# A change to a kernel

A Trainium2 kernel in raw Bass. Each change is traced through the code before it is run; then its result is given, and at the end why.

## The inputs

From the reference program:

~~~python
D_MODEL = 1024
BATCH = 1
SEQ = 256
DEPTH = 2
N_MEM = 256
HEAD_DIM = 64
ROPE_THETA = 500000.0
ROPE_FRACTION = 4
RMS_EPS = 1e-6
NEG_INF = -1e30
TINY = 1e-20
DSA_HEADS = 8
DSA_IDX_HEADS = 8
DSA_IDX_DIM = 32
DSA_TOPK = 256
DSA_QBLOCK = 128
MOBA_HEADS = 8
MOBA_BLOCK = 256
MOBA_TOPK = 3
MOBA_QBLOCK = 32
NSA_HEADS = 16
NSA_GROUPS = 4
NSA_CMP_LEN = 32
NSA_CMP_STRIDE = 16
NSA_SEL_LEN = 64
NSA_SEL_TOPK = 16
NSA_WINDOW = 512
NSA_QBLOCK = 32
NSA_FORCE = 1e4
MEM_HEADS = 4
MEM_HEAD_DIM = 128
D_FF = ((8 * D_MODEL + 3 * 256 - 1) // (3 * 256)) * 256
AB_SIZES = (DSA_HEADS * HEAD_DIM, HEAD_DIM, HEAD_DIM, DSA_IDX_HEADS * DSA_IDX_DIM, DSA_IDX_DIM, DSA_IDX_HEADS, MOBA_HEADS * HEAD_DIM, MOBA_HEADS * HEAD_DIM, MOBA_HEADS * HEAD_DIM)
AB_WIDTH = sum(AB_SIZES)
AB_MIX_WIDTH = (DSA_HEADS + MOBA_HEADS) * HEAD_DIM
C_SIZES = (NSA_HEADS * HEAD_DIM,) + (NSA_GROUPS * HEAD_DIM,) * 6 + (NSA_HEADS * 3,)
C_WIDTH = sum(C_SIZES)
C_MIX_WIDTH = NSA_HEADS * HEAD_DIM
def setup_inputs(seed=0):
    out = dict(first_inputs(seed))
    for name, value in second_inputs(seed + 1).items():
        if name != "x":
            out[name + "_2"] = value
    return out
def setup_inputs(seed=0):
    import zlib
    import numpy as np
    out = dict(_drawn_inputs(seed))
    spreads = {}
    factors = {'norm_mem': 8.0,
     'norm_mem_src': 7.384,
     'dsa_q_norm': 8.0,
     'dsa_k_norm': 8.0,
     'moba_q_norm': 8.0,
     'moba_k_norm': 8.0,
     'nsa_q_norm': 8.0,
     'nsa_kcmp_norm': 8.0,
     'nsa_ksel_norm': 8.0,
     'nsa_kwin_norm': 8.0,
     'nsa_cmp_pos_k': 7.731,
     'mem_q_norm': 8.0,
     'mem_k_norm': 8.0,
     'gm_ln_b_2': 20.39,
     'mla_q_norm_g_2': 8.0,
     'mla_kv_norm_g_2': 4.918,
     'hg_norm_g_2': 23.431,
     'ffn_norm_g_2': 3.654,
     'gm_ln_g_2': 8.0,
     'gm_b_s_2': 2.682,
     'ff_conv_b_2': 8.0}
    for name, (base, spread) in spreads.items():
        noise = np.random.default_rng([zlib.crc32(name.encode()), seed]).standard_normal(out[name].shape)
        drawn = base * np.exp(spread * noise) if base else spread * noise
        out[name] = jnp.asarray(drawn.astype(out[name].dtype))
    for name, factor in factors.items():
        out[name] = (out[name] * factor).astype(out[name].dtype)
    return out
~~~

## The kernel

This version passes the check below. Parts that the changes do not touch are left out, as marked.

~~~python
from contextlib import ExitStack
import numpy as np
import concourse.bass as bass
from concourse import mybir
F32 = mybir.dt.float32
I32 = mybir.dt.int32
ALU = mybir.AluOpType
ACT = mybir.ActivationFunctionType
AX_X = mybir.AxisListType.X
P = 128
TOK = 256
TT = TOK // P
D = 1024
DK = D // P
# ... lines 15 to 26 left out
FT = FF // P
GM_INNER, GM_GROUPS = 2048, 8
# ... lines 29 to 43 left out
def make_plan():
# ... lines 45 to 54 left out
    for i in range(LAYERS2):
        if i % 3 == 0:
            plan += [Linear(f"gm_v{i}", "V", DK, 16, "act"), Linear(f"gm_u{i}", "S", DK, 16, "act"),
                     Linear(f"gm_out{i}", "S", 16, DK, "dve")]
# ... lines 59 to 70 left out
    tile = group = pairs = 0
    freed = {"dve": 0, "act": 0}
    who, used, counts = [], [], [0, 0]
    for lin in plan:
        lin.tile0, lin.g0 = tile, group
# ... lines 76 to 84 left out
        if lin.kind == "S":
# ... lines 86 to 89 left out
            elif lin.name.startswith("gm_u"):
# ... lines 91 to 102 left out
            if lin.name.startswith("gm_out"):
                lin.ktiles = [(0, 4), (4, 3), (7, 1)]
            lin.pairs, lin.at = [], {}
            lin.pair0 = counts[grows]
            at = tile
            for kind, ns in lin.units:
                for n in ns:
                    lin.at[n] = group + len(places)
                    if kind != "pair":
                        places.append([(group + len(places)) % 2])
                        direct = lin.name == "hg_f" or lin.name.startswith("gm_u") or lin.name.startswith("up") and n == 0
                        engines.append("act" if direct else "dve")
                if kind == "pair":
                    lin.pairs.append((ns, at, group + len(places)))
                    places.append(PAIRS[pairs % 2])
                    engines.append("dve")
                    pairs += 1
                at += lin.K * len(ns)
            counts[grows] += len(lin.pairs)
        lin.groups = len(places)
# ... lines 123 to 128 left out
    last, waits = {}, []
# ... lines 130 to 146 left out
PLAN, FREER, TILES, USED, BANK_WAITS = make_plan()
# ... lines 148 to 177 left out
NORM_NSA = (NSA_HEADS + 2 * NSA_GROUPS) * HD
ROWS, NROWS = offsets([("ab", NORM_AB), ("nsa", NORM_NSA), ("kcmp", HD), ("memq0", MEM_DIM), ("memk0", MEM_DIM),
                       ("memq1", MEM_DIM), ("memk1", MEM_DIM), ("mla", MLA_QR + MLA_KVR)])
CONST, NCONST = offsets([("ones", P), ("ident", P), ("freq", 44), ("causal", TT * TOK), ("cmpmask", TT * 16),
                         ("cmpvalid", TT), ("levels", 8 * P), ("tri", P)])
CONST_EARLY = CONST["causal"][0]
GMROW = 2 * GM_INNER + GM_GROUPS * P
AB_IQ, AB_IK, AB_IW, AB_AV, AB_K, AB_Q, AB_BQ, AB_BK, AB_BV = 0, 256, 288, 384, 448, 512, 1024, 1536, 2048
AB_V = 2560
NS_KC, NS_VC, NS_Q, NS_KS, NS_KW, NS_VS, NS_VW, NS_G = 0, 256, 512, 1536, 1792, 2048, 2304, 2560
AB_PARTS = ((AB_K, 9), (AB_BQ, 8), (AB_BK, 8))
NS_PARTS = ((NS_Q, 8), (NS_Q + 512, 8), (NS_KS, 8))
HID, TM, QT = 0, 5632, 11008
QRT, KT, KWT, OT, PB, PT, MEMS = QT + 2048, QT + 4096, QT + 6144, QT + 7168, QT + 9216, QT + 10752, QT + 11776
ARENA = MEMS + 2 * DK * TOK
def build(nc, stream, adaw_d, crow_d, xin, memin, cols_d, rows_d, gmrows_d, gmws_d, cmpw_d, consts_d, pos_d, out_d):
    with ExitStack() as ctx:
        def sb(name, shape, dt=F32):
            return ctx.enter_context(nc.sbuf_tensor(name, shape, dt))
        ring = sb("ring", [P, RING * SLAB * P])
        x = sb("x", [P, DK, TOK])
        h = sb("h", [P, DK, TOK])
        cols = sb("cols", [P, NCOLS])
        cst = sb("cst", [P, NCONST])
        rowt = sb("rowt", [P, NORM_AB])
        arena = sb("arena", [P, ARENA])
        rstd = sb("rstd", [P, 2, TOK])
        mod = sb("mod", [P, LAYERS2, ADA_T])
        fin = sb("fin", [P, 2, 2 * DK])
        crow = sb("crow", [P, D])
        adat = sb("adat", [P, ADA_RING, D])
        rope = sb("rope", [P, 2, TT, 44])
        posi = sb("posi", [P, 2 * TT], I32)
        stat = sb("stat", [P, 7, 56])
        att_s = sb("att_s", [P, 3, 3, 2])
        pair01 = ctx.enter_context(nc.psum_tensor("pair01", [P, 2, 512], F32))
        singles = [ctx.enter_context(nc.psum_tensor(f"bank{i}", [P, 512], F32)) for i in (2, 3, 4)]
        pair56 = ctx.enter_context(nc.psum_tensor("pair56", [P, 2, 512], F32))
        bank7 = ctx.enter_context(nc.psum_tensor("bank7", [P, 512], F32))
        banks = [pair01[:, 0, :], pair01[:, 1, :], *singles, pair56[:, 0, :], pair56[:, 1, :], bank7]
        spair = (pair56, pair01)
        SUMB, SB, TB = 4, (5, 6), (7, 3)
        OB = (4, 2)
        LATE = (2, 3)
        GM_MB = (2, 4)
        sems = {}
        def sem(name):
            if name not in sems:
                sems[name] = ctx.enter_context(nc.semaphore(name))
            return sems[name]
        def view(at, *shape):
            n = int(np.prod(shape))
            v = arena[:, at:at + n]
            names = "abcde"[:len(shape)]
            if len(shape) > 1:
                v = v.rearrange(f"p ({' '.join(names)}) -> p {' '.join(names)}", **dict(zip(names[:-1], shape)))
            return v
        def col(name, i=0, n=1):
            at = COLS[name][0] + i
            return cols[:, at:at + n]
        def const(name):
            at, n = CONST[name]
            return cst[:, at:at + n]
        ident, ones = const("ident"), const("ones")
        causal = const("causal").rearrange("p (t k) -> p t k", t=TT)
        cmpmask = const("cmpmask").rearrange("p (t k) -> p t k", t=TT)
        levels = const("levels").rearrange("p (l s) -> p l s", l=8)
        hid = view(HID, FT, TOK)
        tm = view(TM, TT, 2688)
        qT, qrT, kT, kwT = view(QT, 8, TOK), view(QRT, 8, TOK), view(KT, 8, TOK), view(KWT, 4, TOK)
        oT = view(OT, 8, TOK)
        pb = view(PB, 3, 2, TOK)
        pT = view(PT, 2, 4, P)
        rtmp = view(QT, 4, TT, 44)
        memT, mT = view(MEMS, DK, TOK), view(MEMS + DK * TOK, DK, TOK)
        upW = view(TM + 1280, 2, 4, DK // 2, P)
        downW = [[view(TM + 1024 + m * FT // 2 * P, FT // 2, P) for m in range(3)] + [view(at, FT // 2, P)]
                 for at in (QT, MEMS)]
        upT = (view(QT, 4, DK // 2, P), view(MEMS, 4, DK // 2, P))
        downT = view(QT + 6144, 4, FT // 2, P)
        low, high = view(QT + 2048, 2, 8, P), view(MEMS + 2048, 2, 8, P)
        panelW = (view(QT + 6144, 4, DK, P), view(HID, 4, DK, P))
        wide = view(MEMS + 2048, 8, TOK)
        gm_uW, gm_outW = view(QT + 6144, 2, 4, DK // 2, P), [view(QT + 6144 + DK * P * m, DK, P) for m in range(4)]
        gm_outT = view(QT, 4, DK, P)
        gm_junk = (view(HID + 4096, 1024), view(TM + 4096, 1024))
        gm_t2 = view(HID + 4096, 2, 2 * TT, P)
        selmask = view(HID, TT, TOK)
        score = view(HID + 512, TT, TOK)
        relu = view(HID + 2112, 3, 4, TOK)
        top8 = view(HID + 1536, TT, 8)
        w1k, w1v = view(HID, CMP_LEN, HD), view(HID + 2048, CMP_LEN, HD)
        w2 = view(HID + 4096, 2, HD)
        h1 = view(HID + 4224, 2, NSA_GROUPS, N_CMP)
        kcmp_tm = view(HID + 4352, 2, HD)
        kcmpT = view(HID + 4480, NSA_GROUPS * N_CMP)
        vcmp = view(HID + 4544, NSA_GROUPS, HD)
        blk = view(PB, 2, 2, CMP_LEN, N_CMP)
        gm_v = view(TM, TT, GM_INNER)
        gm_u = view(HID, GM_INNER // P, TOK)
        gm_lng, gm_lnb = view(QT, GM_INNER), view(QT + 2048, GM_INNER)
        gm_bs = view(QT + 4096, GM_GROUPS, P)
        gm_ws = view(QT + 5120, GM_GROUPS, P)
        cqT, ckvT = view(HID, 2, TOK), view(HID + 512, TOK)
        krT = view(KWT, TOK)
        ybuf = view(TM, 4, TOK)
        hg_q, hg_k, hg_b, hg_e = (view(2048 * i, 8, TOK) for i in range(4))
        hg_Q, hg_K, hg_g = (view(2048 * i, 8, TOK) for i in range(4, 7))
        hg_e2 = view(20352, 8, TOK)
        hg_Q2, hg_K2 = view(22528, 8, TOK), view(24576, 8, TOK)
        hg_es, hg_Qs, hg_Ks = (hg_e, hg_e2), (hg_Q, hg_Q2), (hg_K, hg_K2)
        hg_v = view(2048 * 7, TT, 1024)
        hg_W, hg_T, hg_E = view(2048 * 6, 2, 4, DK // 2, P), view(20352, 4, DK // 2, P), view(22528, 2, 8, P)
        hg_a = view(2048 * 8, 3, HG_HEADS, P)
        HGB = (5, 6, 7, 4)
        hg_lb = view(2048 * 8 + 3584, 8, DK)
        hg_o, hg_o2 = view(2048 * 2, TT, 1024), view(2048 * 3, TT, 1024)
        HG_OB, HG_TB = (3, 2, 5, 6), (7, 4)
        units = []
        def add_units(tag, pairs, make):
            first = len(units)
            for pair in range(pairs):
                for qt in range(TT):
                    units.append(make(pair, qt))
            return first, len(units)
        def dsa_unit(pair, qt):
            nk = P * (qt + 1)
            return dict(qt=qt, nk=nk, scale=HD ** -0.5, mask=selmask[:, qt, 0:nk], gate=None, dv=HD,
                        s=[[(qT[HD * e:HD * e + HD, pair, qt * P:qt * P + P], kT[HD * e:HD * e + HD, 0, 0:nk])]
                           for e in range(2)],
                        v=[[tm[:, kt, AB_V:AB_V + HD] for kt in range(qt + 1)]] * 2,
                        out=oT[:, pair, qt * P:qt * P + P], add=False)
        def moba_unit(pair, qt):
            nk = P * (qt + 1)
            return dict(qt=qt, nk=nk, scale=HD ** -0.5, mask=causal[:, qt, 0:nk], gate=None, dv=HD,
                        s=[[(qT[HD * e:HD * e + HD, 4 + pair, qt * P:qt * P + P],
                             kT[HD * e:HD * e + HD, 1 + pair, 0:nk])] for e in range(2)],
                        v=[[tm[:, kt, AB_BV + HD * (2 * pair + e):AB_BV + HD * (2 * pair + e + 1)]
                            for kt in range(qt + 1)] for e in range(2)],
                        out=oT[:, 4 + pair, qt * P:qt * P + P], add=False)
        def nsa_units(kind):
            def make(pair, qt):
                g = pair // 2
                gate = [stat[:, 5 + qt, 3 * (2 * pair + e) + kind:3 * (2 * pair + e) + kind + 1] for e in range(2)]
                if kind == 0:
                    return dict(qt=qt, nk=N_CMP, scale=HD ** -0.5, mask=cmpmask[:, qt, 0:N_CMP], gate=gate, dv=HD,
                                s=[[(qT[HD * e:HD * e + HD, pair, qt * P:qt * P + P],
                                     kcmpT[HD * e:HD * e + HD, g * N_CMP:g * N_CMP + N_CMP])] for e in range(2)],
                                v=[[vcmp[0:N_CMP, g, :]]] * 2, out=oT[:, pair, qt * P:qt * P + P], add=False)
                nk = P * (qt + 1)
                keys, v0 = (kT, NS_VS) if kind == 1 else (kwT, NS_VW)
                return dict(qt=qt, nk=nk, scale=HD ** -0.5, mask=causal[:, qt, 0:nk], gate=gate, dv=HD,
                            s=[[(qrT[HD * e:HD * e + HD, pair, qt * P:qt * P + P],
                                 keys[HD * e:HD * e + HD, g, 0:nk])] for e in range(2)],
                            v=[[tm[:, kt, v0 + HD * g:v0 + HD * g + HD] for kt in range(qt + 1)]] * 2,
                            out=oT[:, pair, qt * P:qt * P + P], add=True)
            return make
        def mem_unit(pair, qt):
            return dict(qt=qt, nk=TOK, scale=MEM_DIM ** -0.5, mask=None, gate=None, dv=MEM_DIM,
                        s=[[(qT[:, 2 * pair + e, qt * P:qt * P + P], kT[:, 2 * pair + e, :])] for e in range(2)],
                        v=[[tm[:, kt, 512 + MEM_DIM * (2 * pair + e):512 + MEM_DIM * (2 * pair + e + 1)]
                            for kt in range(TT)] for e in range(2)],
                        out=oT[:, 2 * pair:2 * pair + 2, qt * P:qt * P + P], add=False)
        def mla_unit(pair, qt):
            nk = P * (qt + 1)
            s = []
            for e in range(2):
# ... lines 345 to 356 left out
        U_MLA = add_units("mla", 4, mla_unit)
        def pair_jobs(c0, n, dst, d0):
            out = []
            for i in range(0, n, 2):
                m = min(2, n - i)
                out.append(dict(srcs=[tm[:, t, c0 + P * (i + j):c0 + P * (i + j + 1)] for j in range(m)
                                      for t in range(TT)], dst=dst[:, d0 + i:d0 + i + m, :]))
            return out
        turn_sets, n_turn = {}, [0]
        def add_turns(name, jobs):
            turn_sets[name] = (n_turn[0], jobs)
            n_turn[0] += len(jobs)
        dupk = view(HID + 1600, TT, 2 * HD)
        dupi = view(HID + 1856, TT, 4 * IDX_DIM)
        dupn = view(OT, TT, 8, 2 * HD)
        dupr = view(HID + 768, TT, 2 * HD)
        add_turns("idx", [dict(srcs=[tm[:, t, AB_IQ + P * j:AB_IQ + P * j + P] for j in range(2) for t in range(TT)],
                               dst=qrT[:, 0:2, :]),
                          dict(srcs=[dupi[:, t, :] for t in range(TT)], dst=qrT[:, 2:3, :])])
        add_turns("ab0", pair_jobs(AB_Q, 4, qT, 0) + [dict(srcs=[dupk[:, t, :] for t in range(TT)], dst=kT[:, 0:1, :])])
        add_turns("ab1", pair_jobs(AB_BQ, 4, qT, 4))
        add_turns("ab2", pair_jobs(AB_BK, 4, kT, 1))
        for i in range(2):
            add_turns(f"memk{i}", pair_jobs(0, 4, kT, 0))
            add_turns(f"memq{i}", pair_jobs(1024, 4, qT, 0))
            if i == 0:
                add_turns("nsa_c", pair_jobs(NS_KC, 4, qrT, 0))
                add_turns("nsa_q", pair_jobs(NS_Q, 8, qT, 0))
                add_turns("nsa_k", [dict(srcs=[dupn[:, t, g + j, :] for j in range(2) for t in range(TT)],
                                         dst=(kT if g < 4 else kwT)[:, g % 4:g % 4 + 2, :]) for g in range(0, 8, 2)])
                add_turns("nsa_qr", pair_jobs(NS_Q, 8, qrT, 0))
        add_turns("mla_q", pair_jobs(0, 2, view(HID, 3, TOK), 0))
        add_turns("mla_kv", [dict(srcs=[tm[:, t, 256:384] for t in range(TT)], dst=view(HID, 3, TOK)[:, 2:3, :])])
        add_turns("mla_kr", [dict(srcs=[dupr[:, t, :] for t in range(TT)], dst=krT.unsqueeze(1))])
        add_turns("mla_qr", pair_jobs(512, 4, qrT, 0))
        NORMS = {}
        for name in (["mix0", "mem", "mem0", "ffn0", "mix1", "mem1", "ffn1"]
                     + [f"{n}2_{i}" for i in range(LAYERS2) for n in ("mix", "ffn")] + ["final"]):
            NORMS[name] = len(NORMS)
        H_DONE, n_h = {}, 0
        for name in NORMS:
            if name != "mem":
                H_DONE[name] = n_h
                n_h += TT * DK
        SHIFTED = {}
        for i in range(LAYERS2):
            for n in ("mix", "ffn"):
                SHIFTED[f"{n}2_{i}"] = len(SHIFTED)
        WHOLE = ("mix0", "mem")
        ROOTS, SQUARES, ADDED, TAILS = {}, {}, {}, {}
        n_root = n_square = n_added = n_tail = 0
        for name in NORMS:
            ROOTS[name], SQUARES[name], ADDED[name], TAILS[name] = n_root, n_square, n_added, n_tail
            n_root += 1 if name in WHOLE else TT
            n_square += DK if name in WHOLE else DK + TAIL
            n_added += 0 if name in WHOLE else DK - TAIL - 1 + TT
            n_tail += 0 if name in WHOLE else TAIL
        SOURCE = {"mem0": "ab_out", "ffn0": "memo0", "mix1": "down0", "mem1": "nsa_out", "ffn1": "memo1",
                  "mix2_0": "down1", "final": f"cdown{LAYERS2 - 1}"}
        for i in range(LAYERS2):
            SOURCE[f"ffn2_{i}"] = (f"gm_out{i}", "mla_o", "hg_o")[i % 3]
            if i:
                SOURCE[f"mix2_{i}"] = f"cdown{i - 1}"
        HALF_FREED = {}
        for name, source in SOURCE.items():
            lin = PLAN[source]
            for n in range(TAIL):
                HALF_FREED[FREER[lin.g0 + lin.groups - TAIL + n][1]] = TAILS[name] + n + 1
        MOVING_SUMS, n_sums = {}, 0
        for lin in PLAN.values():
            if lin.kind == "V":
                MOVING_SUMS[lin.name] = n_sums
                n_sums += 1
            if lin.kind == "S" and not lin.name.startswith("gm_u") and lin.name != "hg_q":
                MOVING_SUMS[lin.name] = n_sums
                n_sums += len(lin.ktiles)
        DOWN_GROUP = [lin.g0 + p + 1 for lin in PLAN.values() if lin.kind == "S" and not lin.grows
                      for p in range(len(lin.pairs))]
        UP_PAIRS = [(t, g, lin.name) for lin in PLAN.values() if lin.kind == "S" and lin.grows
                    for _, t, g in lin.pairs]
# ... lines 437 to 444 stand in the diff
                FIRST[g] = len(FIRST) + 1
        hg_first = [0] + [2 + 4 * lv for lv in range(9)]
        block = ctx.enter_context(nc.Block())
        @block.gpsimd
        def _(pool):
            def rows(n, name, at):
                o, w = ROWS[name]
                pool.dma_start(rowt[:, at:at + w], rows_d[:, o:o + w]).then_inc(sem("rows_in"), 16)
                return at + w
            def ada_tiles(first, last):
                for n in range(first, last):
                    if n >= ADA_RING:
                        pool.wait_ge(sem("ada_done"), n - ADA_RING + 1)
                    pool.dma_start(adat[:, n % ADA_RING, :], adaw_d[n]).then_inc(sem(f"ada_in{n % ADA_RING}"), 16)
            def gm_rows(j):
                pool.wait_ge(sem("gm_free"), 1 + j)
                pool.dma_start(view(QT, GMROW), gmrows_d[j]).then_inc(sem("gm_in"), 16)
                pool.dma_start(gm_ws, gmws_d[j]).then_inc(sem("gm_in"), 16)
            pool.wait_ge(sem("slab_in1"), 16)
            pool.dma_start(crow[:, :], crow_d).then_inc(sem("crow_in"), 16)
            rows(0, "ab", 0)
            pool.wait_ge(sem("rows_in"), 16)
            pool.wait_ge(sem("rows_used0"), 1)
            rows(2, "memk0", rows(1, "memq0", 0))
            pool.wait_ge(sem("rows_in"), 48)
            pool.wait_ge(sem("rows_used1"), 1)
            rows(4, "kcmp", rows(3, "nsa", 0))
            pool.wait_ge(sem("rows_in"), 80)
            ada_tiles(0, ADA_T // 2 + ADA_RING)
            pool.wait_ge(sem("hid_free"), 1)
            pool.dma_start(view(HID, 2 * CMP_LEN * HD + 2 * HD), cmpw_d).then_inc(sem("cmpw_in"), 16)
            pool.wait_ge(sem("cmpw_in"), 16)
            pool.wait_ge(sem("rows_used2"), 1)
            rows(6, "memk1", rows(5, "memq1", 0))
            pool.wait_ge(sem("rows_in"), 112)
            pool.wait_ge(sem("rows_used3"), 1)
            rows(7, "mla", 0)
            pool.wait_ge(sem("rows_in"), 128)
            gm_rows(0)
            ada_tiles(ADA_T // 2 + ADA_RING, 3 * ADA_T + ADA_RING)
            pool.wait_ge(sem("h_done"), H_DONE["mix2_2"] + TT * DK)
            nc.gpsimd.memset(view(2048 * 4, 4096), 0.0)
            nc.gpsimd.memset(hg_K2[:, :, :], 0.0)
            nc.gpsimd.memset(hg_a[:, 0:2, :, :], 0.0).then_inc(sem("hg_zero"), 1)
            pool.wait_ge(sem("freed_dve"), FREER[PLAN["hg_q"].g0 + PLAN["hg_q"].groups - 1][1])
            nc.gpsimd.memset(hg_Q2[:, :, :], 0.0).then_inc(sem("hg_zero"), 1)
            ada_tiles(3 * ADA_T + ADA_RING, 3 * ADA_T + 3 * ADA_RING)
            gm_rows(1)
            ada_tiles(3 * ADA_T + 3 * ADA_RING, LAYERS2 * ADA_T)
            pool.wait_ge(sem("gm_in"), 64)
        @block.tensor
        def _(pe):
            seen, released = [0], [0]
            def mm(out, lhsT, rhs, start, stop):
                return nc.tensor.matmul(out, lhsT, rhs, start=start, stop=stop)
            def tile(t, n=1):
                d = t // SLAB
                while seen[0] <= d:
                    pe.wait_ge(sem(f"slab_in{seen[0] % RING}"), 16 * (seen[0] // RING + 1))
                    seen[0] += 1
                at = t % (RING * SLAB) * P
                return ring[:, at:at + n * P]
            def release(ins, free, t):
                n = t // SLAB - released[0]
                if n > 0 and free:
                    ins.then_inc(sem("slab_used"), n)
                    released[0] += n
            def bank_free(g):
                for engine, n in BANK_WAITS[g].items():
                    if engine == "dve" and n in HALF_FREED:
                        pe.wait_ge(sem("x_half"), HALF_FREED[n])
                    else:
                        pe.wait_ge(sem("freed_" + engine), n)
            def linear(name, moving, ready=None, after=None, norm=None, head=0):
                lin = PLAN[name]
                t, g = lin.tile0, lin.g0
                tail = TAIL if norm is not None else 0
                def whole(n):
                    bank_free(g + n)
                    for k in range(lin.K):
# ... lines 525 to 614 left out
            def seven(name, moving, sums, ready, sums_done, norm=None, after=None):
# ... lines 616 to 634 left out
                def pair(p, t, g):
                    q = lin.pair0 + p
# ... lines 637 to 649 left out
                            pe.wait_ge(sem("up_summed"), q + 1)
                        else:
                            pe.wait_ge(sem("down_summed"), 4 * q + (m + 1 if p == 0 else 4))
# ... lines 653 to 839 left out
            def down(name, norm):
                def ready(at, k, half):
                    if name in ("down0", "down1"):
# ... lines 843 to 881 left out
            def body():
# ... lines 883 to 974 left out
                for i in range(LAYERS2):
                    hin = (lambda k: h[:, k, :])
                    if i % 3 == 0:
# ... lines 978 to 993 left out
                        seven(f"gm_u{i}", hin, upT[1], lambda at, k, half: None, MOVING_SUMS[f"gm_v{i}"] + 1,
                              None, mixes)
                        seven(f"gm_out{i}", lambda k: gm_u[:, k, :], gm_outT,
                              lambda at, k, half: pe.wait_ge(sem("gm_mixed"), GM_GROUPS * n3 + k // 2 + 1),
                              MOVING_SUMS[f"gm_out{i}"] + 3, f"ffn2_{i}")
# ... lines 999 to 1118 left out
        def _(act):
# ... lines 1120 to 1221 left out
            def conv(i):
                lin = PLAN[f"cup{i}"]
                paired = {ns[0]: g for ns, _, g in lin.pairs}
                tapped = sum(len(PLAN[f"cup{j}"].pairs) for j in range(i))
# ... lines 1226 to 1264 left out
            def body():
# ... lines 1266 to 1330 left out
                for i in range(LAYERS2):
                    if i % 3 == 0:
# ... lines 1333 to 1358 left out
                        lin = PLAN[f"gm_u{i}"]
                        deviations(0)
                        p = 0
                        for kind, ns in lin.units:
                            g = lin.at[ns[0]] if kind == "one" else lin.pairs[p][2]
                            if kind == "one":
                                act.wait_ge(sem("mm_done"), g + 1)
                                nc.scalar.activation(gm_u[:, ns[0], :], banks[USED[g][0]][:, 0:TOK], gelu
                                                     ).then_inc(sem("freed_act"), 1)
                            else:
# ... lines 1369 to 1371 left out
                                nc.scalar.activation(gm_u[:, ns[0]:ns[0] + 2, :].rearrange("p a t -> p (a t)"),
# ... lines 1373 to 1405 left out
                    else:
# ... lines 1407 to 1414 left out
                        for p, (ns, _, g) in enumerate(lin.pairs):
# ... lines 1416 to 1424 left out
                        for p, (_, _, g) in enumerate(PLAN["hg_q"].pairs):
# ... lines 1426 to 1463 left out
        def _(dve):
# ... lines 1465 to 1484 left out
            def residual(name, norm, gain, gate=None, between=None, ebuf=None, between_halves=None):
# ... lines 1486 to 1499 left out
                for p in range(len(lin.pairs) if lin.kind == "S" else 0):
                    for r in range(4):
                        if p + 1 < len(lin.pairs):
                            down_weights(name)
# ... lines 1504 to 1574 left out
                four_sums(base, DK // 2, up_own(q)).then_inc(sem("up_summed"), 1)
# ... lines 1576 to 1580 left out
            def down_weights(name):
                lin = PLAN[name]
                q, r = divmod(down_sums[0], 4)
                down_sums[0] += 1
                if q >= lin.pair0 + len(lin.pairs):
                    raise ValueError(name)
                if q:
                    dve.wait_ge(sem("down_read" if r < 3 else "mm_done"), 3 * (q - 1) + r + 1 if r < 3 else DOWN_GROUP[q - 1])
                if r >= 2:
                    dve.wait_ge(sem("down_summed"), 4 * q + r + 1 - 2 + (r == 3))
                base = lin.pairs[q - lin.pair0][1]
                weight_sum(base, lin.K // 2, down_own(name), (0, 2, 1, 3)[r]).then_inc(sem("down_summed"), 1)
# ... lines 1593 to 1701 left out
            def up_tiles(i, early=None):
# ... lines 1703 to 1735 left out
                for _ in range(4):
                    down_weights(f"down{i}")
            def conv(i):
                lin = PLAN[f"cup{i}"]
                paired = {ns[0]: g for ns, _, g in lin.pairs}
                tapped = sum(len(PLAN[f"cup{j}"].pairs) for j in range(i))
# ... lines 1742 to 1785 left out
                for _ in range(4):
                    down_weights(f"cdown{i}")
# ... lines 1788 to 1858 left out
            def body():
# ... lines 1860 to 2008 left out
                residual("down0", "mix1", col("norm_mix1", 0, DK), None, ada_tiles((2, 1, 1, 2, 1, 1, 2, 2, 1)), low)
# ... lines 2010 to 2087 left out
                for i in range(LAYERS2):
                    gate, gain = fin[:, 0, 0:DK], fin[:, 1, DK:2 * DK]
                    modulation(i, 1)
                    if i % 3 == 0:
                        n3 = i // 3
                        lin = PLAN[f"gm_v{i}"]
                        units_done = len(lin.panels) * n3
                        def panel_weights(u):
                            four_sums(lin.panels[u][0], DK, [panelW[u % 2][:, m] for m in range(4)]
                                      ).then_inc(sem("panel_summed"), 1)
                        def panel_out(u, g):
                            dve.wait_ge(sem("first_copied"), FIRST[g])
                            dve.wait_ge(sem("panel_mid"), units_done + u + 1)
                            dve.wait_ge(sem("gm_gelu"), 2 * (units_done + u))
                            second = pair56[:, :, :].rearrange("p b (s q) -> p (b s) q", q=TOK)[:, 1:3, :]
                            middle, last = (banks[b].rearrange("p (s q) -> p s q", q=TOK) for b in (7, 3))
                            link(V.tensor_tensor(wide[:, 0:5:4, :], second, wide[:, 7:8, :].broadcast_to([P, 2, TOK]),
                                                 ALU.add))
                            link(V.tensor_tensor(wide[:, 5:7, :], middle, wide[:, 4:5, :].broadcast_to([P, 2, TOK]),
                                                 ALU.add))
                            V.tensor_tensor(wide[:, 3, :], middle[:, 0, :], wide[:, 6, :], ALU.add
                                            ).then_inc(sem("panel_read"), 1)
                            dve.wait_ge(sem("mm_done"), g + 1)
                            V.tensor_tensor(wide[:, 1:3, :], last, wide[:, 5:7, :], ALU.add
                                            ).then_inc(sem("freed_dve"), 1)
                        dve.wait_ge(sem("h_done"), H_DONE[f"mix2_{i}"] + TT * DK)
                        moving_sums(h, upT[1], 0, DK // 2)
                        panel_weights(0)
                        dve.wait_ge(sem("gm_in"), 32 * (1 + n3))
                        link(V.tensor_tensor(gm_ws, gm_ws, const("tri").unsqueeze(1).broadcast_to(
                            [P, GM_GROUPS, P]), ALU.mult))
                        panel_weights(1)
                        for u, (_, g) in enumerate(lin.panels):
                            panel_out(u, g)
                            if u == 0:
                                panel_weights(2)
                        dve.wait_ge(sem("freed_act"), FREER[lin.g0 + TT - 1][1])
                        dve.wait_ge(sem("gm_gelu"), 2 * (units_done + len(lin.panels)))
                        total, mean, var, inv = (stat[:, 4, TT * j:TT * j + TT] for j in range(4))
                        link(V.tensor_reduce(total, stat[:, 3, 0:8].rearrange("p (t q) -> p t q", t=TT), AX_X, ALU.add))
                        V.tensor_scalar(mean, total, -1.0 / GM_INNER, None, ALU.mult).then_inc(sem("gm_mean"), 1)
                        up_weights()
                        up_weights()
                        dve.wait_ge(sem("gm_sq"), 4 * (1 + n3))
                        V.tensor_reduce(var, stat[:, 3, 8:12].rearrange("p (t q) -> p t q", t=TT), AX_X, ALU.add
                                        ).then_inc(sem("gm_var"), 1)
                        dve.wait_ge(sem("gm_root"), 1 + n3)
                        link(V.reciprocal(inv, var))
                        for t in range(TT):
                            link(V.scalar_tensor_tensor(gm_v[:, t, :], gm_v[:, t, :], mean[:, t:t + 1], gm_lng,
                                                        ALU.add, ALU.mult))
                            ins = V.scalar_tensor_tensor(gm_v[:, t, :], gm_v[:, t, :], inv[:, t:t + 1], gm_lnb,
                                                         ALU.mult, ALU.add)
                        ins.then_inc(sem("gm_v_normed"), 1)
                        lin = PLAN[f"gm_u{i}"]
                        def mixed(m):
                            j = GM_GROUPS * n3 + m
                            dve.wait_ge(sem("gm_mix"), j + 1)
                            if m >= 2:
                                dve.wait_ge(sem("gm_mixed"), j - 1)
                            s = banks[GM_MB[m % 2]][:, :].rearrange("p (a t) -> p a t", t=P)
                            V.tensor_tensor(gm_t2[:, m % 2], s, gm_bs[:, m, :].unsqueeze(1).broadcast_to(
                                [P, 2 * TT, P]), ALU.add).then_inc(sem("gm_mix_read"), 1)
                        def gated(m):
                            j = GM_GROUPS * n3 + m
                            dve.wait_ge(sem("gm_mix_read"), j + 1)
                            if 2 * m in GM_PAIRED:
                                dve.wait_ge(sem("gm_gated"), len(lin.pairs) * n3 + GM_PAIRED.index(2 * m) + 1)
                            else:
                                dve.wait_ge(sem("freed_act"), FREER[lin.at[2 * m + 1]][1])
                            u = gm_u[:, 2 * m:2 * m + 2, :].rearrange("p f (c t) -> p (f c) t", c=TT)
                            V.tensor_tensor(u, u, gm_t2[:, m % 2], ALU.mult).then_inc(sem("gm_mixed"), 1)
                        def mixed_sums(b):
                            j, w = PLAN[f"gm_out{i}"].ktiles[b]
                            dve.wait_ge(sem("gm_mixed"), GM_GROUPS * n3 + j + w)
                            moving_sums(gm_u, gm_outT, j, w)
                        for p, (_, _, g) in enumerate(lin.pairs):
                            if p >= 2:
                                dve.wait_ge(sem("gm_gated"), len(lin.pairs) * n3 + p - 1)
                            combined(g, high[:, p % 2]).then_inc(sem("freed_dve"), 1)
                            for m in ((0,), (1,), (2, 3), (4, 5), (6,))[p]:
                                mixed(m)
# ... lines 2170 to 2180 stand in the diff
                        down_weights(f"gm_out{i}")
                        residual(f"gm_out{i}", f"ffn2_{i}", gain, gate, None, high)
                    elif i % 3 == 1:
                        sums = stat[:, 1, 0:2 * TT]
                        sq = view(HID + 1024, TT, 384)
                        dve.wait_ge(sem("rows_in"), 16 * 8)
                        for w, (name, a, b) in enumerate((("mla_q", 0, MLA_QR), ("mla_kv", MLA_QR, 384))):
                            lin = PLAN[name]
                            for t in range(TT):
                                dve.wait_ge(sem("mm_done"), lin.g0 + t + 1)
                                V.tensor_copy(tm[:, t, a:a + 256], banks[(lin.g0 + t) % 2][:, 0:256]
                                              ).then_inc(sem("freed_dve"), 1)
                                dve.wait_ge(sem("freed_dve"), FREER[lin.g0 + t][1])
                                s = sums[:, 2 * w + t:2 * w + t + 1]
                                link(V.tensor_tensor(sq[:, t, a:b], tm[:, t, a:b], tm[:, t, a:b], ALU.mult))
                                link(V.tensor_reduce(s, sq[:, t, a:b], AX_X, ALU.add))
                                V.tensor_scalar(s, s, 1.0 / (b - a), None, ALU.mult).then_inc(sem("mla_sums"), 1)
                                if w and t == 0:
                                    rotate_at(0, tm[:, 0, 384:448], 1, MLA_ROPE, MLA_ROPE, 12, view(PB, 1024))
                                dve.wait_ge(sem("mla_root"), 2 * w + t + 1)
                                link(V.reciprocal(s, s))
                                ins = V.scalar_tensor_tensor(tm[:, t, a:b], tm[:, t, a:b], s, rowt[:, a:b],
                                                             ALU.mult, ALU.mult)
                            ins.then_inc(sem(name + "_normed"), 1)
                        rotate_at(1, tm[:, 1, 384:448], 1, MLA_ROPE, MLA_ROPE, 12, view(PB, 1024))
                        for t in range(TT):
                            ins = V.tensor_copy(dupr[:, t, :].rearrange("p (a d) -> p a d", a=2),
                                                tm[:, t, 384:448].unsqueeze(1).broadcast_to([P, 2, MLA_ROPE]))
                        ins.then_inc(sem("mla_kr"), 1)
                        evacuate("mla_qr", lambda t, c, w: tm[:, t, 512 + c:512 + c + w])
                        dve.wait_ge(sem("freed_dve"), FREER[PLAN["mla_qr"].g0 + 1][1])
                        rotate(tm[:, :, 512:1024], MLA_HEADS, MLA_ROPE, MLA_ROPE, 12, view(PB, 1024))
                        V.engine_nop().then_inc(sem("mla_rope"), 1)
                        evacuate("mla_va", lambda t, c, w: tm[:, t, 1024 + c:1024 + c + w])
                        attention(*U_MLA)
                        residual("mla_o", f"ffn2_{i}", gain, gate)
                    else:
                        dve.wait_ge(sem("h_done"), H_DONE[f"mix2_{i}"] + TT * DK)
                        moving_sums(h, hg_T, 0, DK // 2)
                        up_weights()
                        up_weights()
                        lb = col("lb", 0, LAYERS2 * DK).rearrange("p (l k) -> p l k", l=LAYERS2)
                        m, s, lo, up = (hg_lb[:, j, :] for j in range(4))
                        link(V.tensor_reduce(m, lb.rearrange("p l k -> p k l"), AX_X, ALU.max))
                        V.tensor_tensor(lb, lb, m.unsqueeze(1).broadcast_to([P, LAYERS2, DK]), ALU.subtract
                                        ).then_inc(sem("lb_max"), 1)
                        dve.wait_ge(sem("lb_exp"), 1)
                        link(V.tensor_reduce(s, lb.rearrange("p l k -> p k l"), AX_X, ALU.add))
                        link(V.reciprocal(s, s))
                        link(V.tensor_reduce(lo, lb[:, 1:i + 1, :].rearrange("p l k -> p k l"), AX_X, ALU.add))
                        link(V.tensor_tensor(lo, lo, s, ALU.mult))
                        link(V.tensor_scalar(up, lo, -1.0, 1.0, ALU.mult, ALU.add))
                        link(V.memset(ones_row, 1.0))
                        lin = PLAN["hg_f"]
                        def forget(t):
                            V.tensor_scalar(hg_b[:, t, :], hg_b[:, t, :], up[:, t:t + 1], lo[:, t:t + 1],
                                            ALU.mult, ALU.add).then_inc(sem("hg_forget"), 1)
                            dve.wait_ge(sem("hg_forget"), t + 1)
                            V.tensor_scalar(hg_k[:, t, :], hg_b[:, t, :], -1.0, 1.0, ALU.mult, ALU.add)
                        def forget_pair(p):
                            dve.wait_ge(sem("hg_sig"), p + 1)
                            forget(2 * p + 2)
                            forget(2 * p + 3)
                        for t in range(2):
                            dve.wait_ge(sem("freed_act"), FREER[lin.at[t]][1])
                            forget(t)
                        for p, (_, _, g) in enumerate(lin.pairs):
                            combined(g, hg_E[:, p % 2]).then_inc(sem("freed_dve"), 1)
                            if p >= 1:
                                forget_pair(p - 1)
                            up_weights()
                        forget_pair(2)
                        for p, (ns, _, g) in enumerate(PLAN["hg_q"].pairs):
                            e = hg_E[:, (p + 1) % 2]
                            link(combined(g, e))
                            V.tensor_copy(hg_q[:, ns[0]:ns[0] + 2, :].rearrange("p a t -> p (a t)"),
                                          e[:, 0:4, :].rearrange("p s q -> p (s q)")).then_inc(sem("freed_dve"), 1)
                            if p < 2:
                                up_weights()
                        for t in range(8):
# ... lines 2261 to 2379 left out
        lin = PLAN[name]
# ... lines 2381 to 2412 left out
def kernel(**inputs):
# ... lines 2414 to 2426 left out
    for i in range(LAYERS2):
        parts[f"cup{i}"], parts[f"cdown{i}"] = a["ff_w_up_2"][i], a["ff_w_down_2"][i]
        if i % 3 == 0:
            w = a["gm_w_in_2"][i // 3]
            parts[f"gm_u{i}"], parts[f"gm_v{i}"], parts[f"gm_out{i}"] = w[:, :2048], w[:, 2048:], a["gm_w_out_2"][i // 3]
# ... lines 2432 to 2486 left out
~~~

## The check

Each version is built for the chip and then run in the instruction-level simulator with its race detector on. The run must end, and the outputs must be finite and agree with the reference within bounds. A version can fail by a data race, a semaphore race, a deadlock, NaN or inf, wrong values, a read of memory that it has not written, or a refusal by the build. The simulator fills memory that was never written with NaN and refuses most reads of bytes that still belong to an earlier tile. The race detector takes semaphore waits and drains, with what follows from them, as order. Queue order serves between TensorE's matmuls and transposes, except in the row-tile case below; on another engine it does not order a compute instruction's write after an earlier compute instruction's read, whatever the distance. It also counts as data races, when nothing orders them, two engines on one PSUM bank and 32-partition quadrant, reads included; two matmuls from different row tiles of one tiling mode into one bank and quadrant; and two Pool instructions in which different Q7 cores both read or both write the same 16 partitions, the cores being counted from each operand's start partition. A wait on an engine's compute instruction covers its earlier compute instructions. Most reads of SBUF or PSUM bytes last written under another tensor's name are refused, padding included.

## Change 1, to the kernel above

~~~diff
--- before.py
+++ after.py
@@ -437,8 +437,12 @@
         def up_own(q):
             name = UP_PAIRS[q][2][:2]
             return [{"gm": gm_uW, "hg": hg_W}.get(name, upW)[:, q % 2, m] for m in range(4)]
+        def gm_out_own(name):
+            lin = PLAN["gm_u" + name[6:]]
+            last = (lin.pair0 + len(lin.pairs) - 1) % 2
+            return [gm_outW[m] for m in (2 - 2 * last, 2 * last, 3 - 2 * last, 2 * last + 1)]
         def down_own(name):
-            return gm_outW if name.startswith("gm_out") else downW[name != "down0"]
+            return gm_out_own(name) if name.startswith("gm_out") else downW[name != "down0"]
         FIRST = {}
         for g, place in enumerate(USED):
             if len(place) > 1:
@@ -2170,11 +2174,12 @@
                                 gated(m)
                             if p + 2 < len(lin.pairs):
                                 up_weights()
+                            if p == 3:
+                                down_weights(f"gm_out{i}")
+                                down_weights(f"gm_out{i}")
                         mixed_sums(0)
-                        down_weights(f"gm_out{i}")
-                        down_weights(f"gm_out{i}")
+                        mixed_sums(1)
                         mixed(7)
-                        mixed_sums(1)
                         gated(7)
                         mixed_sums(2)
                         down_weights(f"gm_out{i}")
~~~

### Trace

1. The diff, hunk by hunk.
- New `gm_out_own(name)`: permutes the four `gm_outW` buffers by the parity `last` of the last `gm_u` pair.
- `down_own`: returns that permutation for gm_out names.
- The first two `down_weights` calls move into the pair loop at `p == 3`. They touch `down_summed`, the ring and two gm_outW buffers.
- `mixed_sums(1)` moves before `mixed(7)`. It touches `gm_outT`, `gm_u` and the moving-sum count.

2. Addresses. `gm_uW = view(QT + 6144, 2, 4, DK // 2, P)` gives 4*4*128 = 2048 elements per slot: slot 0 at QT+6144, slot 1 at QT+8192, ending at QT+10240. `gm_outW[m]` has 1024 elements from `QT + 6144 + DK * P * m`. So W0 and W1 lie in slot 0, W2 and W3 in slot 1. A gm_out sum has K//2 = 8 tiles = 1024 elements, so shapes fit.

3. Which slot do the early sums overwrite? `(0, 2, 1, 3)[r]` gives buffers 0 and 2 for r = 0 and 1. The tuple `((0,), (1,), (2, 3), (4, 5), (6,))[p]` implies five pairs. With last = 0, the list is W2, W0, W3, W1; entries 0 and 2 are W2 and W3, slot 1. With last = 1, it is W0, W2, W1, W3; entries 0 and 2 are W0 and W1, slot 0. Both cases give slot 1-last. `up_own(q)` uses q % 2, and pair 4 has parity `last`, so pair 4's weights are untouched. Pair 3's slot is overwritten. `pair0` and `UP_PAIRS` count the same growing S linears in plan order, so the parities agree.

4. Has PE finished reading pair 3's slot? At p = 3 the order is `combined(g, high[:, p % 2])`, mixed/gated 4 and 5, then the two sums. `combined`'s body is left out, but it must produce the outputs of pair 3 from all its products; `panel_out` shows the style, `dve.wait_ge(sem("mm_done"), g + 1)`. The skill's tensor page says matmuls complete in program order, so that wait covers every read of the slot. The DVE's earlier writes there reached PE through `up_summed`, and so precede that completion too. Closed as far as printed lines allow.

5. Sums r = 2 and 3 go to slot `last`, read by pair 4. They remain after the loop, behind `combined` of pair 4. The wait `4 * q + r + 1 - 2 + (r == 3)` gives 4q+1 and 4q+3, both met by DVE sums already issued in order. Total calls before `residual` remain 2+1+1 = 4, so `down_sums` stays aligned.

6. Do the earlier calls wait on something later? `down_read` needs 3(q-1)+r+1, about the preceding down linear, already finished. Ring tiles of gm_out's first pair (16*2 = 32 tiles) must arrive. PE may still owe pair 4 and units around it: pair 4's sums were issued at p = 2 and the mix reads for m = 4 and 5 are already done. A unit after pair 4 that needs its banks would wait for `combined` of pair 4, now behind the early sums. That would matter only if the ring could not hold those unreleased tiles and the gm_out pair. RING, SLAB and the unit list are left out, so this remains a risk without a printed failure.

7. Moving `mixed_sums(1)`: ktiles (4, 3) makes it wait for `gm_mixed` at 8*n3+7. `gated(6)` is issued at p = 4, so increment 7 is already queued; no self-deadlock. It reads gm_u tiles of m = 4..6, and `gated(7)` writes tiles 14 and 15, disjoint. It writes gm_outT in QT..QT+4096; `gm_bs`, still read by `mixed(7)`, starts at QT+4096. The LayerNorm rows under gm_outT were read before `gm_v_normed`, and sums(0) already writes there. Moving-sum order stays 0, 1, 2.

8. Does `mixed(7)` suffer? It waits `gm_mix` 8*n3+8 and `gm_mixed` 8*n3+6; nothing in sums(1) holds back PE's mix 7, whose bank was freed by `mixed(5)`. Closed.

9. PE must read the permuted buffers. Its own-operand line in `pair` is left out; `down_own` stands outside the engine blocks, where both can call it. `name[6:]` turns "gm_out0" into "0", so `PLAN["gm_u0"]` exists. Later gm_out pairs index the same list, and `down_read` counts operands by position, not by address.

10. The riskiest access is the early write into pair 3's slot; the parity choice together with `combined`'s completion wait closes it. Ring capacity and the unseen PE line stay as residual doubts. The forecast is a pass.

Verdict before the run: it passes the check (chance of passing: 82 in 100).

### Result

The version passed the check. It also gave the right result on a Trainium2 chip.

## Why change 1 passed

A near version failed with a data race:

~~~text
RaceCondition: Single-core race (core 0)
WRITE(arena) without proper synchronization with prior op READ(arena) which is PE instruction #7350, but this WRITE is only synchronized with PE instructions through #7337.
Prior Instruction I-9838 :  PE Matmult wait:S[up_summed]>=86 out=[dt.float32@bank3_set:[[512, 128], [1, 128]]] in=[dt.float32@arena_set+22784:[[26880, 128], [1, 128]], dt.float32@arena_set+19200:[[26880, 128], [1, 128]]] start_tensor_calc=True stop_tensor_calc=False tile_size=(128, 128) tile_position=(0, 0) 
[cut]
~~~

From that version to this one:

~~~diff
--- before.py
+++ after.py
@@ -259,5 +259,5 @@
         panelW = (view(QT + 6144, 4, DK, P), view(HID, 4, DK, P))
         wide = view(MEMS + 2048, 8, TOK)
-        gm_uW, gm_outW = view(QT + 6144, 2, 4, DK // 2, P), [view(QT + 6144 + DK * P * m, DK, P) for m in (2, 0, 3, 1)]
+        gm_uW, gm_outW = view(QT + 6144, 2, 4, DK // 2, P), [view(QT + 6144 + DK * P * m, DK, P) for m in range(4)]
         gm_outT = view(QT, 4, DK, P)
         gm_junk = (view(HID + 4096, 1024), view(TM + 4096, 1024))
@@ -438,6 +438,10 @@
             name = UP_PAIRS[q][2][:2]
             return [{"gm": gm_uW, "hg": hg_W}.get(name, upW)[:, q % 2, m] for m in range(4)]
+        def gm_out_own(name):
+            lin = PLAN["gm_u" + name[6:]]
+            last = (lin.pair0 + len(lin.pairs) - 1) % 2
+            return [gm_outW[m] for m in (2 - 2 * last, 2 * last, 3 - 2 * last, 2 * last + 1)]
         def down_own(name):
-            return gm_outW if name.startswith("gm_out") else downW[name != "down0"]
+            return gm_out_own(name) if name.startswith("gm_out") else downW[name != "down0"]
         FIRST = {}
         for g, place in enumerate(USED):
~~~

The easiest break is the overwrite of weights that the last `gm_u` pair still needs. At `p == 3` the DVE writes the gm_out sums r = 0 and 1 while PE may still be reading pair 4's weights.

`up_own(q)` puts pair q in slot `q % 2`, and `(0, 2, 1, 3)[r]` picks list entries 0 and 2. `gm_out_own` makes those entries W2 and W3 when `last` is 0, and W0 and W1 when it is 1. That is always pair 3's slot, whose matmuls `combined(g, ...)` has likely waited for (its body is left out).

The near version used the fixed order `(2, 0, 3, 1)`, so the early sums always went to W2 and W3, slot 1. Its message names a PE read at arena 19200 under `up_summed>=86`. QT + 8192 = 19200 is the start of W2. By `sem("up_summed"), q + 1` the reader is q = 85, which is odd, so it is in slot 1.

The other input, at 22784, is MEMS, where `upT[1]` lies, as the gm_u call passes. The pair is likely the last of the second gm_u, and the write likely the first early sum; the message names neither. The rule, from the message: a write must be synchronized with the earlier read on another engine, and here the sync reached only PE #7337, short of #7350.

The trace in hindsight. Step 3 decided it: it worked out both parities and found the early sums in slot 1-last, which is what separates the two versions. 

Step 4 leaned on the left-out body of `combined`, step 6 on unprinted RING, SLAB and units, and step 9 on unseen PE lines, including the claim about how `down_read` counts. The pass settles these in the simulator: no race on pair 3's slot, no ring deadlock, and PE reads the permuted buffers correctly. The right result on the chip agrees. No chip run of the near version is shown.

To carry over. When weight sums for the next linear move up into a loop with double-buffered slots, compute which slot each early sum overwrites for both parities of the last pair, since a fixed buffer order can be right for one layer and race in another.
